# A change to a kernel

A Trainium2 kernel in raw Bass. Each change is traced through the code before it is run; then its result is given, and at the end why.

## The inputs

From the reference program:

~~~python
D_MODEL = 1024
BATCH = 1
SEQ = 1024
DEPTH = 2
GRID_W = 64
CTX_LEN = 256
EPS = 1e-6
POOL_GROUPS = 4
POOL_WINDOWS = (2, 4, 8, 16)
POOL_WIDTH = D_MODEL // 4
POOL_GROUP_DIM = POOL_WIDTH // POOL_GROUPS
HEAD_DIM = 128
N_Q_HEADS = (D_MODEL - POOL_WIDTH) // HEAD_DIM
N_KV_HEADS = 2
ATT_WIDTH = N_Q_HEADS * HEAD_DIM
KV_WIDTH = N_KV_HEADS * HEAD_DIM
Q_BLOCK = 128
ROPE_THETA = 10000.0
ROPE_FREQS = HEAD_DIM // 4
EVEN_SPLITS = (POOL_WIDTH, 2 * POOL_WIDTH, 2 * POOL_WIDTH + ATT_WIDTH,
               2 * POOL_WIDTH + ATT_WIDTH + KV_WIDTH, 2 * POOL_WIDTH + ATT_WIDTH + 2 * KV_WIDTH)
EVEN_IN = 2 * POOL_WIDTH + 2 * ATT_WIDTH + 2 * KV_WIDTH
EVEN_MIX = POOL_WIDTH + ATT_WIDTH
HY_ORDER = 2
HY_WIDTH = 3 * D_MODEL // 4
HY_EMB = 33
HY_BANDS = (HY_EMB - 1) // 2
HY_HIDDEN = 64
HY_DECAY_TARGET = 1e-2
HY_FAST_DECAY = 0.3
HY_SLOW_DECAY = 1.5
FN_WIDTH = D_MODEL - HY_WIDTH
ODD_IN = (HY_ORDER + 2) * HY_WIDTH + 2 * FN_WIDTH
ODD_MIX = HY_WIDTH + FN_WIDTH
def setup_inputs(seed=0):
    out = dict(first_inputs(seed))
    for name, value in second_inputs(seed + 1).items():
        if name != "x":
            out[name + "_2"] = value
    return out
def setup_inputs(seed=0):
    import zlib
    import numpy as np
    out = dict(_drawn_inputs(seed))
    spreads = {}
    factors = {'ctx': 8.0,
     'c_ctx': 5.512,
     'b_mod': 5.807,
     'norm_g': 2.7,
     'pool_scale': 5.599,
     'q_norm_g': 8.0,
     'k_norm_g': 8.0,
     'hy_conv_b': 8.0,
     'hy_b1': 7.104,
     'hy_b2': 5.239,
     'hy_freq': 8.0,
     'ssm_a_re_2': 200.0,
     'ssm_a_im_2': 28.344,
     'ssm_log_dt_2': 30.288,
     'ssm_b_re_2': 39.384,
     'ssm_b_im_2': 39.648,
     'ssm_c_re_2': 39.376,
     'ssm_c_im_2': 39.736}
    for name, (base, spread) in spreads.items():
        noise = np.random.default_rng([zlib.crc32(name.encode()), seed]).standard_normal(out[name].shape)
        drawn = base * np.exp(spread * noise) if base else spread * noise
        out[name] = jnp.asarray(drawn.astype(out[name].dtype))
    for name, factor in factors.items():
        out[name] = (out[name] * factor).astype(out[name].dtype)
    return out
~~~

## The kernel

This version passes the check below. Parts that the changes do not touch are left out, as marked.

~~~python
from contextlib import ExitStack
import numpy as np
import concourse.bass as bass
from concourse import mybir
F32 = mybir.dt.float32
F32R = mybir.dt.float32r
BF16 = mybir.dt.bfloat16
ALU = mybir.AluOpType
ACT = mybir.ActivationFunctionType
AX_X = mybir.AxisListType.X
P = 128
D = 1024
T = 1024
H = 512
KB = D // P
CTX = 256
# ... lines 17 to 22 left out
RING = 4
# ... lines 24 to 30 left out
        self.name, self.t0, self.tiles, self.n0, self.dram = name, t0, tiles, n0, dram
def plan():
    stages, t, n, dram = {}, 0, 0, 0
    for name, tiles, outs in (
        ("mod", 24, 0),
        ("ev_in", 24, 24),
        ("ev_out", 32, 8),
        ("fn_in", 4, 4),
        ("od_in", 24, 24),
# ... lines 40 to 52 left out
    ):
        if name.endswith("b"):
            stages[name] = Linear(name, t, tiles, n, stages[name[:-1] + "a"].dram)
        else:
            stages[name] = Linear(name, t, tiles, n, dram)
            dram += tiles
        t += tiles
        n += outs
    return stages
PLAN = plan()
# ... lines 63 to 69 stand in the diff
    pe = act = dve = pool = also = None
def span(base, it, step):
    return it * step + base if step else base
def build(nc, ins, out, stop=None):
    ctx = ExitStack()
    with ctx:
        _build(nc, ctx, ins, out, stop)
def _build(nc, ctx, ins, out, stop):
    def sb(name, words):
        return ctx.enter_context(nc.sbuf_tensor(name, [P, words], F32))
    def sem(name):
        return ctx.enter_context(nc.semaphore(name))
    XT_ = sb("resid", KB * T)
    WR = sb("w_ring", RING * TILE)
    with ExitStack() as first_use:
        HT_ = first_use.enter_context(nc.sbuf_tensor("hidden", [P, KB * T], F32))
        AR = first_use.enter_context(nc.sbuf_tensor("arena", [P, 29184], F32))
# ... lines 87 to 100 left out
    RINV = sb("rinv", T)
    SQ = sb("squares", 2 * H)
    IDENT = sb("ident", P)
    ONES = sb("ones", P)
    VEC = sb("vectors", N_VECS)
    MOD = sb("mods", 96)
    PS = ctx.enter_context(nc.psum_tensor("banks", [P, 8, H], F32))
    def ar(at, words, pattern=None, **kw):
        v = AR[:, at:at + words]
        return v.rearrange(pattern, **kw) if pattern else v
    def three(t, blocks, width):
        return t[:, 0:blocks * width].rearrange("p (k t) -> p k t", k=blocks)
    XT, HT = three(XT_, KB, T), three(HT_, KB, T)
    W = WR[:, :].rearrange("p (s k n) -> p s k n", s=RING, k=KB)
    def vec(name, i=0, n=1):
        c = VECS[name][0] + i
        return VEC[:, c:c + n]
# ... lines 118 to 120 left out
    w_done = [sem(f"w_done{s}") for s in range(RING)]
# ... lines 122 to 136 left out
    def slot(st, j):
        return (st.t0 + j) % RING
    def loads(st, j):
        return (st.t0 + j) // RING + 1
    def wait_tile(eng, st, j, it=None, tiles=0):
        eng.wait_ge(w_full[slot(st, j)], span(16 * loads(st, j), it, 16 * tiles // RING) if it is not None
                    else 16 * loads(st, j))
    def wait_sums(eng, st, j, it=None, tiles=0):
        eng.wait_ge(w_done[slot(st, j)], span(loads(st, j), it, tiles // RING) if it is not None
                    else loads(st, j))
    def wait_pair(eng, st, n, it=None, outs=0):
# ... lines 148 to 157 left out
    def pairs_done(st, outs):
        return [(evicted[p], (st.n0 + outs + 1 - p) // 2) for p in range(2)]
    G0 = PLAN["glu"].t0
    w_hi, w_lo = sem("w_hi"), sem("w_lo")
    def round_ahead(a, st, j, it=None, tiles=0):
# ... lines 163 to 168 left out
    def split_tile(p, st, j, bank, srcs, at, width, it=None, tiles=0, ks=range(KB), first=True, last=True,
# ... lines 170 to 180 left out
        mm.then_inc(w_done[slot(st, j)], 1)
    def matmul_tile(pe, st, j, n, src, it=None, tiles=0, outs=0, width=T, between=None):
        wait_tile(pe, st, j, it, tiles)
        wait_pair(pe, st, n, it, outs)
        s, b = slot(st, j), 2 * pair(st, n)
        for k in range(KB):
# ... lines 187 to 190 left out
            if between is not None:
                between(k)
        mm.then_inc(w_done[s], 1)
    S = []
    n_sem = {key: sem("n_" + key) for key in ("sq_ready", "sq_free", "stat", "mean_in", "centred", "root",
                                              "scaled", "shifted")}
# ... lines 197 to 203 stand in the diff
        segs = [(i, min(H, tokens - i)) for i in range(0, tokens, H)]
        layer = kind == "layer"
        uses = {"sq_ready": KB, "sq_free": KB, "stat": layer, "mean_in": layer, "centred": KB * layer,
                "root": 1, "scaled": KB, "shifted": KB * (shift is not None)}
# ... lines 208 to 211 left out
        class St(Stage):
            between = None
        NORMS[name] = St
        St.done = [(n_sem[key], n_count[key]) for key in ("shifted", "root", "scaled") if uses[key]]
# ... lines 216 to 222 left out
        def pe(pe_):
            wait_done(pe_, first)
            if layer:
                for k in range(summed, KB):
                    mean_block(k)
            for i, (a, w) in enumerate(segs):
                for k in range(KB):
                    j = i * KB + k
                    wait(pe_, "sq_ready", j + 1)
# ... lines 232 to 237 stand in the diff
            nc.scalar.activation(rinv[:, a:a + w], PS[:, 6 + i, 0:w], ACT.Sqrt, scale=1.0 / D,
                                 bias=EPS(eps)).then_inc(n_sem["root"], 1)
        def act_stats(a_, link):
            wait_done(a_, first)
            if layer:
                for i, (a, w) in enumerate(segs):
                    wait(a_, "mean_in", i + 1)
                    nc.scalar.activation(AR[:, scratch + a:scratch + a + w], PS[:, 4 + i, 0:w], ACT.Identity,
                                         scale=1.0 / D).then_inc(n_sem["stat"], 1)
# ... lines 247 to 252 stand in the diff
                        wait(a_, "sq_free", j - 1)
                    nc.scalar.activation(SQ[:, (j % 2) * H:(j % 2) * H + w], src[:, k, a:a + w],
                                         ACT.Square).then_inc(n_sem["sq_ready"], 1)
                    if j == KB + 1:
                        root(a_, 0)
            if len(segs) == 1:
                root(a_, 0)
        def act_shift(a_, link):
            if early is not None:
                wait_done(a_, after)
            for i, (a, w) in enumerate(segs):
                if shift is not None:
                    for k in range(KB):
                        wait(a_, "scaled", i * KB + k + 1)
                        nc.scalar.activation(dst[:, k, a:a + w], dst[:, k, a:a + w], ACT.Identity,
                                             bias=shift(k)).then_inc(n_sem["shifted"], 1)
        def dve(v_, link):
            wait_done(v_, after)
# ... lines 271 to 277 left out
            for i, (a, w) in enumerate(segs):
# ... lines 279 to 283 left out
                if i == 0 and St.between is not None:
                    St.between(v_, wait)
# ... lines 286 to 307 left out
        S.append(St)
        return St.done
# ... lines 310 to 316 stand in the diff
    A_S0 = 21536
    CT = ar(A_Q, KB * CTX, "p (k t) -> p k t", k=KB)
    COS, SIN = ar(A_S0, T), ar(A_S0 + T, T)
    QN, RT = A_S0 + 2 * T, A_S0 + 2 * T + 2 * H
    CTN = ar(A_S0 + 2 * T + 4 * H, KB * CTX, "p (k t) -> p k t", k=KB)
    INVCNT = ar(A_BG, 2 * T, "p (b t) -> p b t", b=2)
# ... lines 323 to 328 stand in the diff
        done = [(mod_done, 2)]
# ... lines 330 to 397 stand in the diff
    EV = ([("val", 0), ("val", 1), ("gate", 0), ("gate", 1), ("k", 0), ("k", 1), ("kctx", 0), ("kctx", 1),
           ("v", 0), ("v", 1), ("vctx", 0), ("vctx", 1)] + [("q", i) for i in range(6)]
          + [("bgate", i) for i in range(6)])
    SEGS = []
    for _j, (_kind, _i) in enumerate(EV):
# ... lines 403 to 413 left out
    def head_dst(kind, i, h, w):
        if kind == "q":
            return Q0[:, i * T + h * H:i * T + h * H + w]
        if kind == "k":
            return K0[:, i, CTX + h * H:CTX + h * H + w]
        return K0[:, i, 0:CTX]
# ... lines 420 to 434 stand in the diff
                    if g >= 2:
# ... lines 436 to 446 left out
            for j, (kind, i) in enumerate(EV):
# ... lines 448 to 461 left out
                else:
                    matmul_tile(p, st, j, j, src, width=width,
                                between=lambda k: heads(j) if k == 1 else None)
            assert all(not segs_of(j) for j in range(len(EV) - 2, len(EV)))
        def act(a, link):
            st = EvIn.st
            wait_done(a, EvIn.after)
            for j in range(len(EV)):
# ... lines 470 to 495 left out
                for g, _, h, w, _r in segs_of(j):
# ... lines 497 to 499 left out
                    nc.scalar.activation(RINV[:, (g % 2) * H:(g % 2) * H + w], PS[:, 4 + g % 2, 0:w], ACT.Sqrt,
# ... lines 501 to 507 stand in the diff
                    kind, i = EV[j - 1]
# ... lines 509 to 512 left out
                    gain = vec("q_g" if kind == "q" else "k_g")
# ... lines 514 to 516 left out
                    dst = AR[:, QN + (r % 2) * H:QN + (r % 2) * H + w] if rotated else head_dst(kind, i, h, w)
# ... lines 518 to 522 left out
                for g, r, h, w, rotated in segs_of(j - 2):
                    if rotated:
# ... lines 525 to 529 left out
                        nc.vector.tensor_tensor(rt, PS[:, 6 + r % 2, 0:w], SIN[:, h * H:h * H + w],
# ... lines 531 to 533 left out
                        dst = head_dst(kind, i, h, w)
                        nc.vector.tensor_tensor(dst, dst, rt, ALU.add).then_inc(e_head, 1)
# ... lines 536 to 542 stand in the diff
                g_.wait_ge(evicted[pair(st, b)], (st.n0 + b) // 2 + 1)
                x = AV[:, b, :]
                link(tt(pa[:, 1:1040], x[:, 0:1039], x[:, 1:1040], ALU.add))
                link(tt(pb[:, 2:1039], pa[:, 1:1038], pa[:, 3:1040], ALU.add))
                if b == 1:
                    link(tt(pa[:, 4:1037], pb[:, 2:1035], pb[:, 6:1039], ALU.add))
                    link(tt(pb[:, 8:1032], pa[:, 4:1028], pa[:, 12:1036], ALU.add))
                for lo, s in ((0, pa), (64, pb)):
                    m = s[lo:lo + 64, 8:8 + T]
                    link(tt(m, m, INVCNT[lo:lo + 64, b, :], ALU.mult))
                    y = x[lo:lo + 64, 8:8 + T]
                    i_ = tt(y, m, y, ALU.subtract)
                    link(i_)
                nc.gpsimd.memset(FLAG[:, 1:2], 0.0).then_inc(pool_mix, 1)
            for g, (j, h, w, rotated) in enumerate(SEGS):
                if not rotated:
                    continue
                r = sum(s[3] for s in SEGS[:g])
                kind, i = EV[j]
                g_.wait_ge(e_qn, g + 1)
                nc.gpsimd.tensor_tensor(head_dst(kind, i, h, w), AR[:, QN + (r % 2) * H:QN + (r % 2) * H + w],
                                        COS[:, h * H:h * H + w], ALU.mult).then_inc(e_cos, 1)
# ... lines 565 to 569 left out
    a_qc, a_s, a_mx, a_neg, a_p, a_rs = (sem("a_" + x) for x in ("qc", "s", "mx", "neg", "p", "rs"))
    a_pn, a_t, a_pta, a_ptb, a_pv, a_o = (sem("a_" + x) for x in ("pn", "t", "pta", "ptb", "pv", "o"))
# ... lines 572 to 576 left out
    class Attention(Stage):
        name = "attention"
        after = EvIn.done
        done = [(a_o, UNITS), (pme, 4)]
        def cycles(eng, fn, link=None, per=0):
# ... lines 582 to 595 left out
            run(20, 28, False)
            run(28, 44, True)
# ... lines 598 to 605 stand in the diff
                        p.wait_ge(pme, h + 1)
                    nc.tensor.matmul(PS[:, 6 + h, :], POOLW_T[:, b, :], AV[:, b, 8 + h * H:8 + h * H + H],
                                     start=True, stop=True).then_inc(pm, 1)
            p.wait_ge(pme, 4)
            def scores(it, u):
                par, kv = u % 2, kv_of(u)
                p.wait_ge(a_qc, span(u + 1, it, 2) if it is not None else u + 1)
                if u >= 2:
                    p.wait_ge(a_pta, span(u - 1, it, 2) if it is not None else u - 1)
                    p.wait_ge(a_ptb, span(u - 1, it, 2) if it is not None else u - 1)
# ... lines 616 to 674 left out
        def dve(v, link):
# ... lines 676 to 702 left out
            def cycle(it, i):
# ... lines 704 to 713 left out
                if i >= 1:
                    q = (i - 1) % 2
                    v.wait_ge(a_pv, v_(i))
                    at = span((i - 1) * P, it, 2 * P) if it is not None else (i - 1) * P
                    nc.vector.tensor_tensor(HT_[:, bass.ds(at + 2 * T, P)], PS[:, 6 + q, 0:P],
                                            BG[:, bass.ds(at, P)], ALU.mult).then_inc(a_o, 1)
# ... lines 720 to 727 left out
        def pool(g, link):
            wait_done(g, Attention.after)
            def copy(it, u):
                v_ = lambda n: span(n, it, 2) if it is not None else n
                if u >= 2:
                    g.wait_ge(a_s, v_(u - 1))
                at = span(u * P, it, 2 * P) if it is not None else u * P
                nc.gpsimd.tensor_copy(AR[:, A_QC + (u % 2) * P:A_QC + (u % 2 + 1) * P],
                                      Q0[:, bass.ds(at, P)]).then_inc(a_qc, 1)
            copy(None, 0)
            copy(None, 1)
            with g.Fori(0, UNITS // 2 - 1) as it:
                copy(it, 2)
                copy(it, 3)
    S.append(Attention)
# ... lines 743 to 768 stand in the diff
            for n in range(8):
                wait_sums(v, st, 4 * n + 3)
                nc.vector.scalar_tensor_tensor(XT[:, n, :], bank2(pair(st, n)), mod(0, 2, n), XT[:, n, :],
# ... lines 772 to 778 stand in the diff
    spilled, unspilled = sem("spilled"), sem("unspilled")
    ev_out_done = done
    h1_done = norm_stage("n_x1", "rms", XT, HT, T, RMS_EPS, lambda k: mod(1, 1, k), lambda k: mod(1, 0, k),
                         ev_out_done, rinv=ar(12800, T))
    B_Z, B_X1, B_X2, B_K, B_Y, B_TMP = 0, 2048, 4096, 6144, 10240, 14336
    B_COLS, B_INVN, B_TAB = 16386, 16397, 16896
    COLS = ar(B_COLS, 11)
# ... lines 786 to 792 stand in the diff
    XO = [ar(B_X1, 2048, "p (b c) -> p b c", b=8), ar(B_X2, 2048, "p (b c) -> p b c", b=8)]
    M1 = XT
    C1 = float(np.float32(6.28125))
    C2 = float(np.float32(TWO_PI - 6.28125))
# ... lines 797 to 805 left out
    mlp_in, hp_mm, hp_arg, hp_sin = sem("mlp_in"), sem("hp_mm"), sem("hp_arg"), sem("hp_sin")
# ... lines 807 to 809 left out
    ANG, ROT_N = AR[0:64, E0 + T + 128:E0 + 2 * T + 128], AR[0:64, E0 + 2 * T + 128:E0 + 3 * T + 128]
    HDN1 = AR[0:64, E0 + 3 * T + 128:E0 + 4 * T + 128]
    class HyPrep(Stage):
        name = "hy_prep"
        done = [(hp_sin, 2)] + h1_done
        def pool(g, link):
            wait_done(g, Attention.done)
            g.dma_start(EMB, ins["hy_emb"]).then_inc(mlp_in, 16)
            g.dma_start(W1, ins["hy_w1"]).then_inc(mlp_in, 16)
            g.dma_start(W2, ins["hy_w2"]).then_inc(mlp_in, 16)
            g.dma_start(COLS, ins["hy_cols"]).then_inc(dft_in, 16)
            g.dma_start(ar(0, 8192, "p (i b t) -> p i b t", i=2, b=8),
                        ins["fn_seq"].rearrange("i (b p) t -> p i b t", p=P)).then_inc(seq_in, 16)
            for i in range(6):
                g.dma_start(TAB[:, i], ins["hy_dft"][i].rearrange("(b p) n -> p b n", p=P)).then_inc(dft_in, 16)
            wait_done(g, ev_out_done)
            g.dma_start(spill, XT).then_inc(spilled, 16)
        def products(p, i):
            p.wait_ge(mlp_in, 48)
            if i:
                p.wait_ge(hp_sin, 1)
# ... lines 831 to 833 left out
        def angles(v, link, i):
            v.wait_ge(hp_mm, 2 * (i + 1))
            if i:
                v.wait_ge(hp_sin, 1)
            link(nc.vector.tensor_scalar(ANG, PS[0:64, 5:7, :].rearrange("p b t -> p (b t)"),
# ... lines 839 to 848 stand in the diff
    FIN, FGT = ar(12288, 2048, "p (k t) -> p k t", k=2), ar(14336, 2048, "p (k t) -> p k t", k=2)
    CH = ar(8192, 1024, "p (i k n) -> p i k n", i=2, k=2)
# ... lines 851 to 854 left out
    class Fourier(Stage):
        name = "fn_in"
        st = PLAN["fn_in"]
        done = pairs_done(PLAN["fn_in"], 4) + [(f_out, 2)]
        def pool(g, link):
            wait_done(g, HyPrep.done)
            g.dma_start(CH, ins["fn_ch"].rearrange("i (k p) n -> p i k n", p=P)).then_inc(ch_in, 16)
            g.dma_start(FNW, ins["fn_w"].rearrange("(k p) n -> p k n", p=P)).then_inc(ch_in, 16)
        def pe(p):
            st = Fourier.st
            wait_done(p, HyPrep.done)
# ... lines 866 to 896 left out
        def act(a, link):
            st = Fourier.st
            wait_done(a, HyPrep.done)
            for n in range(4):
                wait_sums(a, st, n)
                dst = FIN[:, n, :] if n < 2 else FGT[:, n - 2, :]
# ... lines 903 to 929 left out
    g_h, g_dec, g_g, g_abs, g_sum, g_pm, g_inv = (sem("g_" + x) for x in ("h", "dec", "g", "abs", "sum", "pm", "inv"))
# ... lines 931 to 945 left out
    class Hyena(Stage):
        name = "od_in"
        st = PLAN["od_in"]
        done = pairs_done(PLAN["od_in"], 24) + [(g_d, 6)]
        def pool(g, link):
            wait_done(g, Fourier.done)
            for c in range(3):
                if c:
                    g.wait_ge(z_new, 8 * c)
                    g.wait_ge(i_skip, 2 * c)
                g.dma_start(SQ[:, 0:768], ins["hy_rows"][c]).then_inc(rows_in, 16)
                for o in range(2):
                    n = 2 * c + o
                    if n:
                        g.wait_ge(g_h, 8 * n)
                    g.dma_start(W3S[0:64, :], ins["hy_w3"][n]).then_inc(w3_in, 16)
                    g.wait_ge(z_t, 4 * (n + 1))
                    g.wait_ge(rows_in, 16 * (c + 1))
                    nc.gpsimd.tensor_tensor(Z1, Z1, SKIP[o].unsqueeze(1).broadcast_to([P, 8, 256]),
                                            ALU.mult).then_inc(i_skip, 1)
# ... lines 966 to 1043 left out
        def act(a, link):
            st = Hyena.st
            wait_done(a, Fourier.done)
            for c in range(3):
                if c:
                    a.wait_ge(g_d, 2 * c)
                for i in range(7):
# ... lines 1051 to 1062 left out
                    if i:
                        q, ii = 6 * c + i - 1, i - 1
                        dst = (Z1, XO[0], XO[1])[ii // 2]
# ... lines 1066 to 1207 left out
        st = PLAN["od_out"]
        done = pairs_done(PLAN["od_out"], 8)
        def pool(g, link):
            wait_done(g, Hyena.done)
            g.dma_start(HT, spill).then_inc(unspilled, 16)
# ... lines 1213 to 1232 left out
    at = [0]
# ... lines 1234 to 1268 left out
        done = [(s5_ready, 1)]
# ... lines 1270 to 1384 left out
        done = [(s5_part, KB)]
        def pool(g, link):
            tt = nc.gpsimd.tensor_tensor
            wait_done(g, x2_done)
            for q in range(4):
                if q:
                    S5Prep.powers_c(g, link, q)
                    g.wait_ge(s5_st, q)
                    S5Prep.phases(g, link, q)
                j0 = q * QP
                link(nc.gpsimd.tensor_copy(MAGC, M8[:, j0:j0 + QP].unsqueeze(2).broadcast_to([P, QP, NC])))
                nc.gpsimd.memset(MAGC[:, :, 0:1], 0.0).then_inc(s5_e, 1)
            wait_done(g, [(s5_st, 4), (s5_v, 4), (s5_k, 16)])
            for a, b, s_, v_, back in ((0, 6, y_out, 16 * CK * 3, y_in), (6, 8, y_out3, 16 * CK, y_in3)):
                g.wait_ge(s_, v_)
                g.dma_start(YT[:, a:b].rearrange("p k t c -> p k (t c)"),
                            y_dram.rearrange("(k p) t c -> p k (t c)", p=P)[:, a:b]).then_inc(back, 16)
# ... lines 1402 to 1573 left out
        st = PLAN["glu"]
        done = [(z_part, KB)]
# ... lines 1576 to 1632 left out
    done = split_residual("s5_out", "ln0", PTB, (z_part, 0), XT, [])
    done = norm_stage("ln0", "layer", XT, XT, T, LN_EPS, lambda k: vec("ln_mix_g", k), lambda k: vec("ln_mix_b", k),
                      done, summed=KB - 1)
# ... lines 1636 to 1638 left out
    PIECES = [range(a, min(a + KB, FB)) for a in range(0, FB, KB)]
    def ffn_half(i, half, norm, after):
# ... lines 1641 to 1645 left out
        def split_input(v, half, x0, shifted=None):
# ... lines 1647 to 1657 left out
        class St(Stage):
            name, also, done = down.name, gu.name, pairs_done(down, 8)
            def pe(p):
# ... lines 1661 to 1665 left out
                with p.Fori(0, 2) as it:
                    for n in range(4):
                        wait_pair(p, down, n, it, 4)
                        for c, ks in enumerate(PIECES):
                            if n == 0:
                                p.wait_ge(hid, hid0 + 2 + ks[-1] + 1)
                            split_tile(p, down, 3 * n + c, 2 * pair(down, n), [HHI, HLO], 0, H, it, 12, ks,
                                       first=(c == 0), last=(c == len(PIECES) - 1))
# ... lines 1674 to 1718 left out
    def ffn(i, after):
        for half in range(2):
            after = ffn_half(i, half, "ln%d" % i, [] if half else after)
# ... lines 1722 to 1724 left out
    SBD = 64
# ... lines 1726 to 1731 left out
    RROW, RB, RW = 4, 5, 3
# ... lines 1733 to 1735 left out
    MASK = ar(C0 + 7 * T + RROW * (T + 8) + (RB + RW) * H, P)
    assert C0 + 7 * T + RROW * (T + 8) + (RB + RW) * H + P <= 29184
# ... lines 1738 to 1744 stand in the diff
        qb, c, hd = UN[u % NU]
        return qb, c, hd, min(H, P * (qb + 1) - H * c)
# ... lines 1747 to 1756 left out
    class Stick(Stage):
        name = "qkv"
        st = PLAN["qkv"]
        after = ffn0_done
        done = [(sb_o, 2 * n_pairs), (sb_pv, BU)]
# ... lines 1762 to 1788 left out
        def pe(p):
# ... lines 1790 to 1793 left out
            for t in range(BU // 2 + 3):
                pp = 2 * t // NU
                if t < BU // 2:
# ... lines 1797 to 1799 left out
                    for s in (2 * t, 2 * t + 1):
                        if s >= 3:
                            p.wait_ge(sb_s, s - 2)
                        rows = slice(SBD * (s % 2), SBD * (s % 2) + SBD)
                        mm = nc.tensor.matmul(PS[:, 2 + s % 3, 0:w], QS[pp % 2][rows, qb * P:(qb + 1) * P],
                                              KS[pp % 2][rows, c * H:c * H + w], start=True, stop=not leads(s),
                                              skip_group_check=True)
# ... lines 1807 to 1822 left out
                if t >= 3:
# ... lines 1824 to 1830 left out
                    for b in range(w // P):
                        for hd in range(2):
                            mm = nc.tensor.matmul(PS[SBD * hd:SBD * hd + SBD, 7, (qb % 4) * P:(qb % 4 + 1) * P],
# ... lines 1834 to 1836 left out
                                                  skip_group_check=True)
                            if b == w // P - 1:
                                mm.then_inc(sb_pv, 1)
                if t < BU // 2 and pp + 1 < n_pairs:
                    e = 2 * t % NU
                    for kind, k in TILE_STEPS[e:e + (3 if e == NU - 2 else 2)]:
# ... lines 1843 to 1849 stand in the diff
            def linear(pp, i):
                wait_sums(a, Stick.st, 3 * pp + i)
                if i == 0:
                    nc.scalar.activation(VCH, bank2(0), ACT.Identity).then_inc(sb_vc, 1)
                else:
                    if pp >= 2:
                        a.wait_ge(sb_z, (pp - 1) * NU)
                    nc.scalar.activation((QS, KS)[i - 1][pp % 2], bank2(0), ACT.Identity).then_inc((sb_q, sb_k)[i - 1], 1)
# ... lines 1858 to 1860 left out
            for s in range(BU + 4):
# ... lines 1862 to 1871 left out
                if s >= 4:
# ... lines 1873 to 1877 left out
                    nc.scalar.activation(WT[u % RW][:, 0:w], PS[:, 5 + u % 2, 0:w], ACT.Identity).then_inc(sb_e, 1)
                if s < BU and s // NU + 1 < n_pairs and s % NU in (7, 16, 23):
                    i = (7, 16, 23).index(s % NU)
                    linear(s // NU + 1, i)
# ... lines 1882 to 1888 stand in the diff
                nc.vector.memset(RR[r][:, T:T + 1], 1.0).then_inc(sb_mask, 1)
            nc.vector.memset(FLAG[:, 2:3], 0.0).then_inc(sb_r, 1)
            for k in range(KB):
                v.wait_ge(xp_hi, k + 1)
                nc.vector.tensor_tensor(PTB[:, 1, k, :], XT[:, k, :], PTB[:, 0, k, :].bitcast(F32),
# ... lines 1894 to 1901 left out
            v.wait_ge(sb_mask, 1 + RROW)
            linear_v(0)
            for s in range(BU + 7):
                if s < BU:
                    w = unit(s)[3]
                    v.wait_ge(sb_s, s + 1)
                    if leads(s):
                        first = 1.0
                    else:
                        v.wait_ge(sb_r, s)
                        first = row_at(s, 1)[:, w - 1:w]
# ... lines 1913 to 1933 left out
    class OutputParts(Stage):
        name = "sb_parts"
        def act(a, link):
            wait_done(a, Stick.done)
            a.dma_start(HT, spill).then_inc(x2_back, 16)
            for k in range(KB):
                nc.scalar.activation(PTA[:, 0, k, :], XT[:, k, :], ACT.Identity).then_inc(o_hi, 1)
# ... lines 1941 to 1947 left out
    done = split_residual("sb_out", "ln1", PTA, (o_lo, 0), HT, [(x2_back, 16)])
    done = norm_stage("ln1", "layer", XT, XT, T, LN_EPS, lambda k: vec("ln_mix_g", 8 + k),
                      lambda k: vec("ln_mix_b", 8 + k), done,
                      summed=KB - 1)
    done = ffn(1, done)
# ... lines 1953 to 1955 left out
    for st in (PLAN[n] for n in PLAN if n in [s.name for s in stages] or n in [s.also for s in stages]):
        if runs and runs[-1][1] == st.t0 and runs[-1][2] + st.t0 - runs[-1][0] == st.dram:
            runs[-1][1] = st.t0 + st.tiles
        else:
            runs.append([st.t0, st.t0 + st.tiles, st.dram])
    n_tiles = runs[-1][1]
    if stop is not None:
        runs[-1][1] += RING
    block = ctx.enter_context(nc.Block())
# ... lines 1965 to 1971 stand in the diff
            with sp.Fori(1 if t0 == 0 else 0, (t1 - t0) // RING) as it:
                for s in range(RING):
                    sp.wait_ge(w_done[s], it if t0 == 0 else span(t0 // RING, it, 1))
                    sp.dma_start(W[:, s], ins["weights"][bass.ds(span(dram + s, it, RING), 1)]
                                 .rearrange("a p (k n) -> p (a k) n", k=KB)).then_inc(w_full[s], 16)
        result = out.rearrange("(k p) t -> p k t", p=P)
        if stop is not None:
            wait_done(sp, stages[-1].done)
            sp.dma_start(result, XT).then_inc(out_done, 16)
            sp.wait_ge(out_done, 16)
        else:
            for i in range(4):
                sp.wait_ge(n_sem["shifted"], n_count["shifted"] - 2 * KB + 4 * (i + 1))
                ks, ts = slice(4 * (i % 2), 4 * (i % 2) + 4), slice(i // 2 * H, (i // 2 + 1) * H)
                sp.dma_start(result[:, ks, ts], XT[:, ks, ts]).then_inc(out_done, 16)
            sp.wait_ge(out_done, 64)
# ... lines 1988 to 1994 left out
        link = Link(act, "act")
# ... lines 1996 to 2000 left out
        link = Link(dve, "dve")
# ... lines 2002 to 2006 left out
        link = Link(pool, "pool")
# ... lines 2008 to 2051 left out
def pack_vectors(x):
    cols = {
# ... lines 2054 to 2056 left out
    plain = {"b_mod": x["b_mod"], "norm_g": x["norm_g"], "pool_scale": x["pool_scale"], "q_g": x["q_norm_g"],
             "k_g": x["k_norm_g"], "conv_b": x["hy_conv_b"], "final_g": x["final_g"], "ssm_d": x["ssm_d_2"],
             "ln_mix_g": x["ln_mix_g_2"], "ln_mix_b": x["ln_mix_b_2"], "ln_ffn_g": x["ln_ffn_g_2"],
             "ln_ffn_b": x["ln_ffn_b_2"]}
    for name, a in plain.items():
        cols[name] = a.reshape(-1, P).T
    for name in ("hy_b1", "hy_b2", "hy_freq"):
# ... lines 2064 to 2069 stand in the diff
    inv_freq = 10000.0 ** (-np.arange(32) / 32)
    p = np.arange(P)
# ... lines 2072 to 2084 left out
def pack(inputs):
# ... lines 2086 to 2091 left out
    pool_w = np.zeros((2, P, P), np.float32)
# ... lines 2093 to 2098 left out
def more_arrays(x, arrays):
# ... lines 2100 to 2106 left out
    rows = np.concatenate([deltas.astype(f32).reshape(1, 3, 256), x["hy_skip"][0].reshape(2, 3, 256)])
# ... lines 2108 to 2115 left out
    first = np.ones((P, 1))
    first[0] = 0.0
# ... lines 2118 to 2123 left out
    st = np.outer(np.arange(T), np.arange(H)) % T
# ... lines 2125 to 2140 left out
def kernel(**inputs):
# ... lines 2142 to 2145 left out
    ins = {n: nc.dram_tensor("in_" + n, a.shape, F32, kind="ExternalInput").ap() for n, a in arrays.items()}
# ... lines 2147 to 2150 left out
~~~

## The check

Each version is built for the chip and then run in the instruction-level simulator with its race detector on. The run must end, and the outputs must be finite and agree with the reference within bounds. A version can fail by a data race, a semaphore race, a deadlock, NaN or inf, wrong values, a read of memory that it has not written, or a refusal by the build. The simulator fills memory that was never written with NaN and refuses most reads of bytes that still belong to an earlier tile.

## Change 1, to the kernel above

~~~diff
--- before.py
+++ after.py
@@ -63,7 +63,8 @@
 VECS = {}
 for _name, _n in (("cond", 16), ("b_mod", 48), ("norm_g", 16), ("pool_scale", 2), ("q_g", 1), ("k_g", 1),
                   ("conv_w", 54), ("conv_b", 18), ("hy_b1", 1), ("hy_b2", 1), ("hy_freq", 1), ("final_g", 8),
-                  ("ssm_d", 8), ("ln_mix_g", 16), ("ln_mix_b", 16), ("ln_ffn_g", 16), ("ln_ffn_b", 16)):
+                  ("ssm_d", 8), ("ln_mix_g", 16), ("ln_mix_b", 16), ("ln_ffn_g", 16), ("ln_ffn_b", 16),
+                  ("pick", 2)):
     VECS[_name] = (sum(n for _, n in VECS.values()), _n)
 N_VECS = sum(n for _, n in VECS.values())
 class Stage:
@@ -197,7 +198,7 @@
     n_count = dict.fromkeys(n_sem, 0)
     NORMS = {}
     def norm_stage(name, kind, src, dst, tokens, eps, gain, shift, after, scratch=0, rinv=None,
-                   early=None, summed=0):
+                   early=None, summed=0, seg_in=None, filler=None):
         rinv = RINV if rinv is None else rinv
         first = after if early is None else early[0]
         base = dict(n_count)
@@ -232,6 +233,8 @@
                     mm = nc.tensor.matmul(PS[:, 6 + i, 0:w], ONES[:, :], SQ[:, (j % 2) * H:(j % 2) * H + w],
                                           start=(k == 0), stop=(k == KB - 1))
                     mm.then_inc(n_sem["sq_free"], 1)
+                    if filler is not None:
+                        filler(pe_, j)
         def root(a_, i):
             a, w = segs[i]
             wait(a_, "sq_free", (i + 1) * KB)
@@ -247,6 +250,8 @@
             for i, (a, w) in enumerate(segs):
                 for k in range(KB):
                     j = i * KB + k
+                    if seg_in is not None and k == 0:
+                        a_.wait_ge(seg_in[i], 16)
                     if layer:
                         wait(a_, "centred", j + 1)
                     if j >= 2:
@@ -310,7 +315,8 @@
     EPSV = sb("eps", 2)
     def EPS(e):
         return EPSV[:, 0:1] if e == RMS_EPS else EPSV[:, 1:2]
-    vec_in, x_in, ctx_in, tab_in = sem("vec_in"), sem("x_in"), sem("ctx_in"), sem("tab_in")
+    vec_in, ctx_in, tab_in = sem("vec_in"), sem("ctx_in"), sem("tab_in")
+    x_in = [sem(f"x_in{i}") for i in range(2)]
     consts = sem("consts")
     cond_ready, mod_ready, mod_done = sem("cond_ready"), sem("mod_ready"), sem("mod_done")
     A_AV, A_AG, A_Q, A_K, A_BG, A_V = 0, 2080, 4128, 10272, 12832, 18976
@@ -323,6 +329,21 @@
     PA, PB = A_BG + 2 * T, A_BG + 2 * T + 1040
     AV = ar(A_AV, 2080, "p (b t) -> p b t", b=2)
     AG = ar(A_AG, 2 * T, "p (b t) -> p b t", b=2)
+    W3S = sb("w3_slice", H)
+    COND = W3S[:, 0:256].rearrange("p (k m) -> p k m", k=KB)
+    A_MROW = 6176
+    MROW = ar(A_MROW, 6 * H, "p (b n) -> p b n", b=6)
+    MROW_BANK = (0, 1, 2, 3, 5, 0)
+    mrow_out, mod_sum = sem("mrow_out"), sem("mod_sum")
+    def mod_rows(p, st, j, bank, at):
+        wait_tile(p, st, j)
+        for k in range(KB):
+            q = 32 * (k % 4)
+            mm = nc.tensor.matmul(PS[q:q + 32, bank, at:at + P], COND[:, k, :], W[:, slot(st, j), k, :],
+                                  start=(k < 4), stop=(k >= 4), skip_group_check=True)
+        mm.then_inc(w_done[slot(st, j)], 1)
+    def mod_turn(rows, at):
+        return nc.tensor.matmul(PS[:, 4, at:at + 2], rows, vec("pick", 0, 2), start=True, stop=True)
     class Setup(Stage):
         name = "mod"
         st = PLAN["mod"]
@@ -330,68 +351,102 @@
         def sp(s):
             s.dma_start(VEC[:, :], ins["vecs"]).then_inc(vec_in, 16)
         def loads(s):
+            x = ins["xT"].rearrange("(k p) t -> p k t", p=P)
             s.dma_start(CT, ins["ctxT"].rearrange("(k p) t -> p k t", p=P)).then_inc(ctx_in, 16)
-            s.dma_start(XT, ins["xT"].rearrange("(k p) t -> p k t", p=P)).then_inc(x_in, 16)
-            s.dma_start(COS, ins["rope"][0]).then_inc(tab_in, 16)
-            s.dma_start(SIN, ins["rope"][1]).then_inc(tab_in, 16)
-            s.dma_start(INVCNT, ins["invcnt"].rearrange("b p t -> p b t")).then_inc(tab_in, 16)
-            s.dma_start(IDENT[:, :], ins["ident"]).then_inc(tab_in, 16)
+            for i in range(2):
+                s.dma_start(XT[:, :, i * H:(i + 1) * H], x[:, :, i * H:(i + 1) * H]).then_inc(x_in[i], 16)
         def act(a, link):
             Setup.loads(a)
             a.wait_ge(vec_in, 16)
-            nc.scalar.activation(vec("cond", 0, 16), vec("cond", 0, 16), ACT.Silu).then_inc(cond_ready, 1)
+            a.wait_ge(consts, 4)
+            nc.scalar.activation(COND[:, :, 0:2], vec("cond", 0, 16).rearrange("p (k c) -> p k c", c=2),
+                                 ACT.Silu).then_inc(cond_ready, 1)
             for early in (CTX_EARLY, X_EARLY):
                 early[1][1](a, link)
+        def pool(g, link):
+            wait_sums(g, Setup.st, 11)
+            g.dma_start(ROT[:, :], ins["rope_swap"]).then_inc(tab_in, 16)
+            g.dma_start(COS, ins["rope"][0]).then_inc(tab_in, 16)
+            g.dma_start(SIN, ins["rope"][1]).then_inc(tab_in, 16)
+            g.dma_start(INVCNT, ins["invcnt"].rearrange("b p t -> p b t")).then_inc(tab_in, 16)
+            g.dma_start(IDENT[:, :], ins["ident"]).then_inc(tab_in, 16)
+            g.dma_start(POOLW_T, ins["pool_w"].rearrange("b p n -> p b n")).then_inc(tab_in, 16)
+        def tile(p, j):
+            b = j // 4
+            if j == 20:
+                p.wait_ge(mrow_out, 1)
+            mod_rows(p, Setup.st, j, MROW_BANK[b], (j % 4) * P)
+        def between(first):
+            return lambda p, j: Setup.tile(p, first + j // 2) if j % 2 else None
+        def turn(p, tiles):
+            for j in tiles:
+                p.wait_ge(mrow_out, j // 4 + 1)
+                mm = mod_turn(MROW[:, j // 4, (j % 4) * P:(j % 4 + 1) * P], 2 * j)
+            mm.then_inc(mod_sum, 1)
         def pe(p):
-            st = PLAN["mod"]
             p.wait_ge(cond_ready, 1)
-            for a, b in ((0, 3), (3, 6)):
-                with p.Fori(a, b) as it:
-                    for j in range(4):
-                        wait_tile(p, st, j, it, 4)
-                        s = slot(st, j)
-                        for k in range(KB):
-                            mm = nc.tensor.matmul(PS[:, 4, bass.ds(it * 8 + 2 * j, 2)], W[:, s, k, :],
-                                                  vec("cond", 2 * k, 2), start=(k == 0), stop=(k == KB - 1))
-                        mm.then_inc(w_done[s], 1)
-                if a == 0:
-                    for early in (CTX_EARLY, X_EARLY):
-                        early[1][0](p)
+            p.wait_ge(vec_in, 16)
+            for j in range(2):
+                Setup.tile(p, j)
+            for early in (CTX_EARLY, X_EARLY):
+                early[1][0](p)
+            for j in range(14, 16):
+                Setup.tile(p, j)
+            Setup.turn(p, range(16))
+            for j in range(16, 24):
+                Setup.tile(p, j)
+            Setup.turn(p, range(16, 24))
+        def rows_out(v, b):
+            wait_sums(v, Setup.st, 4 * b + 3)
+            nc.vector.tensor_copy(MROW[:, b, :], PS[:, MROW_BANK[b], :]).then_inc(mrow_out, 1)
         def dve(v, link):
+            nc.vector.memset(W3S[:, 0:256], 0.0).then_inc(consts, 1)
             nc.vector.memset(ONES[:, :], 1.0).then_inc(consts, 1)
             nc.vector.memset(EPSV[:, 0:1], RMS_EPS).then_inc(consts, 1)
             nc.vector.memset(EPSV[:, 1:2], LN_EPS).then_inc(consts, 1)
-            for early in (CTX_EARLY, X_EARLY):
-                early[1][2](v, link)
-            for s in range(RING):
-                v.wait_ge(w_done[s], 6)
-            modulation(link, 0)
-            v.wait_ge(tab_in, 64)
-            v.wait_ge(x_in, 16)
+            Setup.rows_out(v, 0)
+            CTX_EARLY[1][2](v, link)
+            for b in range(1, 4):
+                Setup.rows_out(v, b)
+            X_EARLY[1][2](v, link)
+            v.wait_ge(vec_in, 16)
+            v.wait_ge(mod_sum, 1)
+            modulation(link, 0, 0, 16)
+            for half in x_in:
+                v.wait_ge(half, 16)
             v.wait_ge(ctx_in, 16)
             nc.vector.memset(AR[:, A_AV:A_AV + 2080], 0.0).then_inc(mod_done, 1)
+        def gates(v, link):
+            for b in (4, 5):
+                Setup.rows_out(v, b)
+            v.wait_ge(mod_sum, 2)
+            modulation(link, 0, 16, 24)
     S.append(Setup)
-    def modulation(link, layer):
-        m = MOD[:, 48 * layer:48 * layer + 48].rearrange("p (n c) -> p n c", c=2)
-        link(nc.vector.tensor_tensor(m, PS[:, 4, 48 * layer:48 * layer + 48].rearrange("p (n c) -> p n c", c=2),
-                                     vec("b_mod", 24 * layer, 24).unsqueeze(2).broadcast_to([P, 24, 2]), ALU.add))
-        nc.vector.scalar_tensor_tensor(m[:, 8:16, :], m[:, 8:16, :], 1.0,
-                                       vec("norm_g", 8 * layer, 8).unsqueeze(2).broadcast_to([P, 8, 2]),
-                                       ALU.add, ALU.mult).then_inc(mod_done, 1)
+    def modulation(link, layer, n0, n1):
+        at = 48 * layer
+        m = MOD[:, at:at + 48].rearrange("p (n c) -> p n c", c=2)
+        last = nc.vector.tensor_tensor(
+            m[:, n0:n1, :], PS[:, 4, at + 2 * n0:at + 2 * n1].rearrange("p (n c) -> p n c", c=2),
+            vec("b_mod", 24 * layer + n0, n1 - n0).unsqueeze(2).broadcast_to([P, n1 - n0, 2]), ALU.add)
+        if n0 == 0:
+            link(last)
+            last = nc.vector.scalar_tensor_tensor(m[:, 8:16, :], m[:, 8:16, :], 1.0,
+                                                  vec("norm_g", 8 * layer, 8).unsqueeze(2).broadcast_to([P, 8, 2]),
+                                                  ALU.add, ALU.mult)
+        last.then_inc(mod_done, 1)
     def mod(layer, what, k, c=0):
         i = 2 * (24 * layer + 8 * what + k) + c
         return MOD[:, i:i + 1]
-    CTX_EARLY, X_EARLY = [[(ctx_in, 16), (consts, 3)]], [[(x_in, 16), (consts, 3)]]
+    CTX_EARLY, X_EARLY = [[(ctx_in, 16), (consts, 4)]], [[(consts, 4)]]
     done = norm_stage("n_ctx", "rms", CT, CTN, CTX, RMS_EPS, lambda k: mod(0, 1, k, 1), lambda k: mod(0, 0, k, 1),
-                      Setup.done, rinv=ar(A_AG, CTX), early=CTX_EARLY)
+                      Setup.done, rinv=ar(A_AG, CTX), early=CTX_EARLY, filler=Setup.between(2))
     h0_done = norm_stage("n_x0", "rms", XT, HT, T, RMS_EPS, lambda k: mod(0, 1, k), lambda k: mod(0, 0, k), done,
-                         early=X_EARLY)
+                         early=X_EARLY, seg_in=x_in, filler=Setup.between(6))
     ROT = sb("rope_swap", P)
     Q0, BG = ar(A_Q, 6 * T), ar(A_BG, 6 * T)
     K0 = ar(A_K, N_KV * KEYS, "p (h t) -> p h t", h=N_KV)
     V0 = ar(A_V, (KEYS // P) * N_KV * HD, "p (b n) -> p b n", b=KEYS // P)
     POOLW_T = ar(A_S0 + 6144, 2 * P, "p (b n) -> p b n", b=2)
-    rot_in, pw_in = sem("rot_in"), sem("pw_in")
     e_sq, e_ss, e_root, e_qn = sem("e_sq"), sem("e_ss"), sem("e_root"), sem("e_qn")
     e_rot, e_rt, e_cos, e_head = sem("e_rot"), sem("e_rt"), sem("e_cos"), sem("e_head")
     pool_mix = sem("pool_mix")
@@ -420,15 +475,12 @@
     class EvIn(Stage):
         name = "ev_in"
         st = PLAN["ev_in"]
-        after = h0_done
+        after = h0_done + [(mod_done, 3)]
         done = pairs_done(PLAN["ev_in"], 24) + [(e_head, N_ROT), (pool_mix, 2), (e_qn, len(SEGS))]
-        def sp(s):
-            s.dma_start(ROT[:, :], ins["rope_swap"]).then_inc(rot_in, 16)
-            s.dma_start(POOLW_T, ins["pool_w"].rearrange("b p n -> p b n")).then_inc(pw_in, 16)
         def pe(p):
             st = EvIn.st
             wait_done(p, EvIn.after)
-            p.wait_ge(rot_in, 16)
+            p.wait_ge(tab_in, 96)
             def heads(j):
                 for g, _, h, w, _r in segs_of(j - 1):
                     p.wait_ge(e_sq, g + 1)
@@ -501,7 +553,9 @@
                                          scale=1.0 / HD, bias=EPS(RMS_EPS)).then_inc(e_root, 1)
         def dve(v, link):
             st = EvIn.st
+            Setup.gates(v, link)
             wait_done(v, EvIn.after)
+            v.wait_ge(tab_in, 96)
             for j in range(len(EV) + 2):
                 ss = segs_of(j - 1)
                 for n, (g, r, h, w, rotated) in enumerate(ss):
@@ -536,7 +590,7 @@
         def pool(g_, link):
             st = EvIn.st
             wait_done(g_, EvIn.after)
-            g_.wait_ge(tab_in, 64)
+            g_.wait_ge(tab_in, 96)
             pa, pb = ar(PA, 1040), ar(PB, 1040)
             tt = nc.gpsimd.tensor_tensor
             for b in range(2):
@@ -598,8 +652,7 @@
             run(44, UNITS + 1, False)
         def pe(p):
             wait_done(p, Attention.after)
-            p.wait_ge(pw_in, 16)
-            p.wait_ge(tab_in, 64)
+            p.wait_ge(tab_in, 96)
             for b in range(2):
                 for h in range(2):
                     if b:
@@ -743,26 +796,30 @@
     class EvOut(Stage):
         name = "ev_out"
         st = PLAN["ev_out"]
-        done = pairs_done(PLAN["ev_out"], 8) + [(mod_done, 3)]
+        done = pairs_done(PLAN["ev_out"], 8) + [(mod_done, 4)]
+        rows = ar(13824, 768, "p (i n) -> p i n", i=2)
         def pe(p):
             st = EvOut.st
             wait_done(p, Attention.done)
-            def modulation_tile(n, i):
-                j, c = 4 * n + i, 48 + 2 * (3 * n + i)
-                wait_tile(p, st, j)
-                for k in range(KB):
-                    mm = nc.tensor.matmul(PS[:, 4, c:c + 2], W[:, slot(st, j), k, :], vec("cond", 2 * k, 2),
-                                          start=(k == 0), stop=(k == KB - 1))
-                mm.then_inc(w_done[slot(st, j)], 1)
             for n in range(8):
+                if n:
+                    p.wait_ge(mrow_out, 6 + n)
                 for i in range(3):
-                    modulation_tile(n, i)
+                    mod_rows(p, st, 4 * n + i, 7, i * P)
                 matmul_tile(p, st, 4 * n + 3, n, MT)
                 if n in (4, 6):
                     HyPrep.products(p, n // 2 - 2)
+                p.wait_ge(mrow_out, 6 + n + 1)
+                for i in range(3):
+                    mm = mod_turn(EvOut.rows[:, n % 2, i * P:(i + 1) * P], 48 + 2 * (3 * n + i))
+            mm.then_inc(mod_sum, 1)
         def act(a, link):
             wait_done(a, Attention.done)
-            HyPrep.sines(a)
+            for n in range(8):
+                if n in (5, 7):
+                    HyPrep.sine(a, (n - 5) // 2)
+                wait_sums(a, EvOut.st, 4 * n + 2)
+                nc.scalar.activation(EvOut.rows[:, n % 2, :], PS[:, 7, 0:384], ACT.Identity).then_inc(mrow_out, 1)
         def dve(v, link):
             st = EvOut.st
             wait_done(v, Attention.done)
@@ -772,7 +829,8 @@
                                                ALU.mult, ALU.add).then_inc(evicted[pair(st, n)], 1)
                 if n in (4, 6):
                     HyPrep.angles(v, link, n // 2 - 2)
-            modulation(link, 1)
+            v.wait_ge(mod_sum, 3)
+            modulation(link, 1, 0, 24)
     S.append(EvOut)
     done = EvOut.done
     spill = nc.dram_tensor("resid_spill", (D, T), F32, kind="Internal").ap().rearrange("(k p) t -> p k t", p=P)
@@ -786,7 +844,6 @@
     INVN = ar(B_INVN, 256)
     TAB = ar(B_TAB, 6 * 4 * H, "p (i b n) -> p i b n", i=6, b=4)
     FCE, FCO, FSE, FSO, ICE, ISE = (TAB[:, i] for i in range(6))
-    W3S = sb("w3_slice", H)
     HDN = RINV
     CWSW = SQ[:, :].rearrange("p (m n) -> p m n", m=2)
     Z1 = ar(B_Z, 2048, "p (b c) -> p b c", b=8)
@@ -839,10 +896,9 @@
                                          vec("hy_b%d" % (i + 1))[0:64], vec("hy_freq")[0:64], ALU.add, ALU.mult))
             reduce_angle(v, link, ANG, ROT_N)
             nc.vector.memset(FLAG[:, 0:1], 0.0).then_inc(hp_arg, 1)
-        def sines(a):
-            for i, dst in enumerate((HDN1, HDN[0:64, :])):
-                a.wait_ge(hp_arg, i + 1)
-                nc.scalar.activation(dst, ANG, ACT.Sin).then_inc(hp_sin, 1)
+        def sine(a, i):
+            a.wait_ge(hp_arg, i + 1)
+            nc.scalar.activation((HDN1, HDN[0:64, :])[i], ANG, ACT.Sin).then_inc(hp_sin, 1)
     S.append(HyPrep)
     SEQ = ar(0, 8192, "p (i b t) -> p i b t", i=2, b=8)
     FAB = ar(8192, 4096, "p (b n) -> p b n", b=8)
@@ -1738,7 +1794,7 @@
     UN = [(4 * half + b, c, hd) for half in (1, 0) for b in range(4) for c in range(half, -1, -1) for hd in range(2)]
     NU = len(UN)
     BU = NU * n_pairs
-    tri_in, sb_mask = sem("tri_in"), sem("sb_mask")
+    sb_mask = sem("sb_mask")
     sb_q, sb_k, sb_vc, sb_vt, sb_v = (sem("sb_" + x) for x in ("q", "k", "vc", "vt", "v"))
     sb_z, sb_s, sb_r, sb_w, sb_t, sb_e, sb_pv, sb_o = (sem("sb_" + x) for x in ("z", "s", "r", "w", "t", "e", "pv", "o"))
     def unit(u):
@@ -1843,7 +1899,7 @@
                         Stick.portion(p, pp + 1, kind, k)
         def act(a, link):
             wait_done(a, Stick.after)
-            a.dma_start(MASK, ins["tri"]).then_inc(tri_in, 16)
+            a.dma_start(MASK, ins["tri"]).then_inc(vec_in, 16)
             a.dma_start(spill, XT).then_inc(x2_spilled, 16)
             for k in range(KB):
                 nc.scalar.activation(PTB[:, 0, k, :], XT[:, k, :], ACT.Identity).then_inc(xp_hi, 1)
@@ -1882,7 +1938,7 @@
                     round_ahead(a, Stick.st, 3 * (s // NU + 1) + i)
         def dve(v, link):
             wait_done(v, Stick.after)
-            v.wait_ge(tri_in, 16)
+            v.wait_ge(vec_in, 32)
             nc.vector.tensor_copy(IDENT_B[:, :], IDENT[:, :])
             nc.vector.tensor_copy(MASK_B[:, :], MASK).then_inc(sb_mask, 1)
             for r in range(RROW):
@@ -1965,7 +2021,6 @@
     @block.sync
     def _(sp):
         Setup.sp(sp)
-        EvIn.sp(sp)
         for s in range(RING):
             sp.dma_start(W[:, s], ins["weights"][s].rearrange("p (k n) -> p k n", k=KB)).then_inc(w_full[s], 16)
         for t0, t1, dram in runs:
@@ -2064,6 +2119,7 @@
         col = np.zeros((P, 1), np.float32)
         col[0:64, 0] = x[name][0]
         cols[name] = col
+    cols["pick"] = (np.arange(P)[:, None] % 32 == np.arange(2)[None]).astype(np.float32)
     return np.concatenate([cols[name] for name in VECS], 1)
 def shape_tables():
     t = np.arange(T)
~~~

### Trace

1. The diff in order.
- `VECS` gains `pick` (2 columns).
- `norm_stage` gains `seg_in` and `filler`.
- `x_in` becomes two semaphores.
- `W3S` moves up and hosts `COND`. `MROW` sits at arena 6176, with banks 0, 1, 2, 3, 5, 0. New semaphores are `mrow_out` and `mod_sum`.
- Setup's act, pe and dve are rewritten, with pool and `gates` added. `modulation` takes a range.
- `tab_in` goes from 64 to 96, and `rot_in` and `pw_in` go away. EvIn additionally waits `mod_done` 3.
- EvOut uses bank 7, `rows` at 13824, and `mod_done` 4.
- `sines` becomes `sine`.
- `tri_in` merges into `vec_in`.

2. `mod_rows` arithmetic. `COND[:, k, :]` is [128, 32] and `W[:, slot, k, :]` is [128, 128], so the output is [32, 128] at partition q = 0, 32, 64, 96. k=0..3 start one quadrant each and k=4..7 add to the same four. By the Trainium skill's PSUM page, a starting matmul clears bits over bank × written quadrant only and leaves data alone. The next tile at `at`=128 therefore clears bits of finished columns and harms no sum. Four tiles fill 512 columns on 128 partitions, so `rows_out` reads only written words. The TensorE page lists 0/32/64/96 as column tile starts, so 96 is legal.

3. `mod_turn`. Stationary [128, 128] rows times `pick` [128, 2]: `pick` is 1 where p % 32 == c. Row q+c holds condition c's partial sum for k%4 = q/32, and the four sum to the full product. Rows 2..31 of each quadrant come from zero columns of `COND`: finite zeros times zero. The values match the old product up to rounding.

4. Who writes `COND` first? DVE memsets 256 words (`consts` 1), and ACT waits `consts` 4 before Silu writes columns 0:2. PE waits `cond_ready`, then `vec_in` 16 for `pick`. `consts` has four printed increments and the waits ask for 4. `COND` must live until EvOut. The next printed write of `W3S` is Hyena's DMA after `Fourier.done`, later than EvOut.

5. Tile count. Tiles 0,1 come directly. The ctx filler has j=1,3,5,7, giving 2..5. The x filler has j=1,3..15, giving 6..13. Then 14,15 and 16..23 follow. That is all 24, in ring order, so `wait_tile` and the loader's `w_done` counts keep pace. The fillers write banks 0..3 between the norm's matmuls in banks 6 and 7, so the open group's bits survive.

6. Does any wait in Setup close a cycle? DVE: `rows_out(0)` needs tile 3 (w_done[3] >= 1), reached inside the ctx filler, which needs only ACT squares. Ctx reciprocal work follows. Then `rows_out` 1..3 need tiles 7, 11, 15. The x sums on PE need ACT only, and ACT's roots need `sq_free`, not DVE. `turn(range(16))` needs `mrow_out` 4, already due. `mod_sum` 1 frees `modulation`. Tile 20 waits `mrow_out` 1 before bank 0 is reused. `turn(16..24)` needs 5 and 6, given by `gates` at the head of EvIn's DVE part; the DVE norms before it wait for ACT and `mod_done` 2, not for PE. No cycle.

7. Bank 4: can `turn(16..24)` write while DVE reads columns 0:32? It waits `mrow_out` 5, whose copy DVE issues after the linked read. Ordered. `gates` reads columns 32:48 after `mod_sum` 2.

8. EvIn reuses banks 0..5. Its PE waits `EvIn.after` with `mod_done` 3. Increments are modulation 1, memset 2, gates 3. Gates increments after reading bank 5, bank 0 and bank 4, so no overlap. Q writes at 4128..10272 cover `MROW` 6176..9248. ACT and DVE also wait for 3, which follows PE's last `mod_sum`.

9. Arena during Setup: AV 0..2080, the ctx norm's rinv 2080..2336, CT 4128..6176, MROW to 9248, INVCNT 12832.., COS/SIN 21536..23584, CTN 25632..27680, POOLW_T 27680..27936. No two overlap.

10. x halves. ACT waits `seg_in[i]` at k=0 of each segment, before `Square`. The other XT reader, the DVE norm, follows Setup's waits on both halves. `X_EARLY` dropping `x_in` leaves PE reading only SQ.

11. Pool loads: six DMAs, 96 in total. EvIn PE, DVE, Pool and Attention PE wait 96, the full sum, so the shared semaphore cannot pass early. The Pool issue waits w_done[3] >= 3, which PE reaches without Pool. Gpsimd plain copies are legal.

12. EvOut, t0=48: ACT waits tile 4n+2 in slot 2, count 13+n, then copies bank 7 columns 0:384 to `rows[n%2]`. n=0: PE waits 7 before the turn, 6 from Setup plus 1. n=1: `mod_rows` waits 7. n=7: waits 13, then 14. Does ACT n+2 overwrite rows still being read? It waits tile 4(n+2)+2, issued after turn n on PE, and the skill states that matmuls complete in program order. Bank 7's earlier reader in Attention ended with `a_o`. HyPrep uses 5:7, meaning banks 5 and 6.

13. Sine placement. PE at n=4 runs products(0), then waits 11, given by ACT's n=4 copy, before any sine. DVE angles(0) gives `hp_arg` 1, and ACT at n=5 takes it, then copies. PE n=6 products(1) waits `hp_sin` 1, already due. ACT n=7 waits `hp_arg` 2 from DVE n=6, fed by products(1). It does not lock.

14. `rows` 13824..14592: n_x1's rinv is 12800..13824, COLS 16386, TAB 16896, fn_seq 0..8192. `E0` is on a left-out line. Its block is at least 4T+128 = 4224 words, and 13824..16386 has only 2562, so it most likely lies in 8192..12800, clear of `rows`.

15. `modulation(link, 1, 0, 24)` waits `mod_sum` 3 and gives `mod_done` 4, which `EvOut.done` asks for.

16. `vec_in` reuse: ACT issues the MASK DMA long after every wait for 16, and DVE asks for 32, the total. Semaphores: four removed, four added. SBUF: printed tensors sum to 8192+4096+8192+29184+1024+1024+128+128+241+96+2+512+128 = 52947 words, 211,788 bytes, against about 212,800. Left-out buffers that do not lie over `hidden` and `arena` share the rest. Growth is 8 bytes, up to 32 if padded, so a refusal is unlikely but not excluded.

17. Forecast: no fault stands. The riskiest new access is bank 0's second use by tile 20 and then by EvIn, closed by `p.wait_ge(mrow_out, 1)` and `(mod_done, 3)`. The remaining doubt lies in left-out waits and in the builder's view of column tiles.

Verdict before the run: it passes the check (chance of passing: 83 in 100).

### Result

The version passed the check. It also gave the right result on a Trainium2 chip.

## Why change 1 passed

A near version failed with a semaphore race:

~~~text
SemaphoreRace: Activation (I-11765) waits for semaphore $124 x_in >= 16, which can be met by Activation (I-11740) (incremented it to 16) and also by Activation (I-11741) (incremented it to 32): on hardware the wait may pass after either.
~~~

From that version to this one:

~~~diff
--- before.py
+++ after.py
@@ -252,5 +252,5 @@
                     j = i * KB + k
                     if seg_in is not None and k == 0:
-                        a_.wait_ge(seg_in, 16 * (i + 1))
+                        a_.wait_ge(seg_in[i], 16)
                     if layer:
                         wait(a_, "centred", j + 1)
@@ -316,5 +316,6 @@
     def EPS(e):
         return EPSV[:, 0:1] if e == RMS_EPS else EPSV[:, 1:2]
-    vec_in, x_in, ctx_in, tab_in = sem("vec_in"), sem("x_in"), sem("ctx_in"), sem("tab_in")
+    vec_in, ctx_in, tab_in = sem("vec_in"), sem("ctx_in"), sem("tab_in")
+    x_in = [sem(f"x_in{i}") for i in range(2)]
     consts = sem("consts")
     cond_ready, mod_ready, mod_done = sem("cond_ready"), sem("mod_ready"), sem("mod_done")
@@ -354,5 +355,5 @@
             s.dma_start(CT, ins["ctxT"].rearrange("(k p) t -> p k t", p=P)).then_inc(ctx_in, 16)
             for i in range(2):
-                s.dma_start(XT[:, :, i * H:(i + 1) * H], x[:, :, i * H:(i + 1) * H]).then_inc(x_in, 16)
+                s.dma_start(XT[:, :, i * H:(i + 1) * H], x[:, :, i * H:(i + 1) * H]).then_inc(x_in[i], 16)
         def act(a, link):
             Setup.loads(a)
@@ -412,5 +413,6 @@
             v.wait_ge(mod_sum, 1)
             modulation(link, 0, 0, 16)
-            v.wait_ge(x_in, 32)
+            for half in x_in:
+                v.wait_ge(half, 16)
             v.wait_ge(ctx_in, 16)
             nc.vector.memset(AR[:, A_AV:A_AV + 2080], 0.0).then_inc(mod_done, 1)
@@ -1898,5 +1900,5 @@
         def act(a, link):
             wait_done(a, Stick.after)
-            a.dma_start(MASK, ins["tri"]).then_inc(tab_in, 16)
+            a.dma_start(MASK, ins["tri"]).then_inc(vec_in, 16)
             a.dma_start(spill, XT).then_inc(x2_spilled, 16)
             for k in range(KB):
@@ -1937,5 +1939,5 @@
         def dve(v, link):
             wait_done(v, Stick.after)
-            v.wait_ge(tab_in, 112)
+            v.wait_ge(vec_in, 32)
             nc.vector.tensor_copy(IDENT_B[:, :], IDENT[:, :])
             nc.vector.tensor_copy(MASK_B[:, :], MASK).then_inc(sb_mask, 1)
~~~

The easiest place to break was the split load of `XT`. `loads` issues two DMAs back to back from Activation, one per 512-column half, and the early squares read the first half while the second may still be in flight.

The near version gave both DMAs the one semaphore `x_in` and waited `16 * (i + 1)`. Its message names a wait for 16 that I-11740 (to 16) or I-11741 (to 32) can meet. These are likely the two half loads, and I-11765 likely the first segment's `Square` or its wait.

The rule is in the message, and the Trainium skill's DMA page agrees. Up to 16 engines finish independently, so a later DMA's early increments can fill an earlier one's count while its data is still landing.

In this version `x_in[i]` has one DMA as its only source. `a_.wait_ge(seg_in[i], 16)` therefore needs all of that half's increments, and the DVE loop `for half in x_in` asks for both halves. The near version's DVE wait for 32 was the full sum; the message faults only the wait for 16. Stale squares on a chip from the shared semaphore: not run.

The trace in hindsight. The forecast was right. Step 10 came nearest: it places `seg_in[i]` before each segment's first `Square`. It does not say why two semaphores are needed, and step 17 ranks bank 0's reuse as the riskiest access instead, so the real risk is closed only in part. Step 11 applies the full-sum argument to `tab_in` but not to the halves. Step 14 guessed where `E0` lies, step 16 could not add up the left-out buffers, and step 10's DVE norm rests partly on left-out lines. The pass settles the space doubt for the build and shows no fault from the other two under this check. The column tiles at 0, 32, 64 and 96 were accepted by the build and gave right values in the separate chip run.

To carry over. When one DMA load is split so that compute can start on its first part, check that each partial wait has a semaphore fed by that part's DMA alone; where the parts' DMAs are all issued from one engine, as here from Activation, a shared semaphore is sound for the full sum, or where each increment that a wait does not count is ordered after that wait or after the increments it counts.
